# A change to a kernel

A Trainium2 kernel in raw Bass. Each change is traced through the code before it is run; then its result is given, and at the end why.

## The inputs

From the reference program:

~~~python
D_MODEL = 1024
BATCH = 1
SEQ = 512
DEPTH = 1
DEC_BATCH = 8
DEC_SEQ = 8
PAST_LEN = 4096
PAGE_SIZE = 128
RET_HEADS = 4
RET_DK = 128
RET_DV = 128
GLA_HEADS = 4
GLA_DK = 64
GLA_DV = 128
GLA_GATE_RANK = 16
GLA_GATE_NORM = 16.0
CHUNK = 64
ROPE_BASE = 10000.0
N_EXPERTS = 64
TOP_K = 8
N_GROUPS = 8
TOPK_GROUPS = 4
EXPERT_FF = 256
SHARED_FF = 256
ROUTED_SCALE = 2.5
MOE_BLOCK = 128
EPS = 1e-6
RET_QK_W = RET_HEADS * RET_DK
RET_V_W = RET_HEADS * RET_DV
GLA_QK_W = GLA_HEADS * GLA_DK
GLA_V_W = GLA_HEADS * GLA_DV
MIX_W = RET_V_W + GLA_V_W
IN_WIDTHS = (RET_QK_W, RET_QK_W, RET_V_W, RET_V_W,
             GLA_QK_W, GLA_QK_W, GLA_V_W, GLA_V_W, GLA_GATE_RANK)
IN_W = sum(IN_WIDTHS)
IN_SPLITS = tuple(int(s) for s in np.cumsum(IN_WIDTHS)[:-1])
kernel_name = "hybrid_retention_gla_moe_step"
_drawn_inputs = setup_inputs
def setup_inputs(seed: int = 0) -> dict:
    key = jax.random.key(seed)
    ks = jax.random.split(key, 32)
    f32 = jnp.float32
    def nrm(k, shape, scale):
        return jax.random.normal(k, shape, f32) * scale
    L = DEPTH
    D = D_MODEL
    return {
        "x_prompt": nrm(ks[0], (BATCH, SEQ, D), 1.0),
        "x_sample": nrm(ks[1], (DEC_BATCH, DEC_SEQ, D), 1.0),
        "state_ret": nrm(ks[2], (L, DEC_BATCH, RET_HEADS, RET_DK, RET_DV), 0.5),
        "state_gla": nrm(ks[3], (L, DEC_BATCH, GLA_HEADS, GLA_DK, GLA_DV), 1.0),
        "c_prompt": nrm(ks[4], (BATCH, D), 1.0),
        "c_sample": nrm(ks[5], (DEC_BATCH, D), 1.0),
        "w_ada": nrm(ks[6], (L, D, 6 * D), 0.2 * D ** -0.5),
        "b_ada": nrm(ks[7], (L, 6 * D), 0.02),
        "norm_pre_mix": 1.0 + nrm(ks[8], (L, D), 0.05),
        "norm_post_mix": 1.0 + nrm(ks[9], (L, D), 0.05),
        "norm_pre_ffn": 1.0 + nrm(ks[10], (L, D), 0.05),
        "norm_post_ffn": 1.0 + nrm(ks[11], (L, D), 0.05),
        "w_in": nrm(ks[12], (L, D, IN_W), D ** -0.5),
        "gla_gate_up": nrm(ks[13], (L, GLA_GATE_RANK, GLA_QK_W), GLA_GATE_RANK ** -0.5),
        "gla_gate_bias": nrm(ks[14], (L, GLA_QK_W), 0.1),
        "ret_norm_w": 1.0 + nrm(ks[15], (L, RET_HEADS, RET_DV), 0.05),
        "ret_norm_b": nrm(ks[16], (L, RET_HEADS, RET_DV), 0.02),
        "gla_norm_w": 1.0 + nrm(ks[17], (L, GLA_HEADS, GLA_DV), 0.05),
        "w_out": nrm(ks[18], (L, MIX_W, D), MIX_W ** -0.5),
        "w_router": nrm(ks[19], (L, D, N_EXPERTS), D ** -0.5),
        "router_bias": nrm(ks[20], (L, N_EXPERTS), 0.01),
        "w_exp_gate": nrm(ks[21], (L, N_EXPERTS, D, EXPERT_FF), D ** -0.5),
        "w_exp_up": nrm(ks[22], (L, N_EXPERTS, D, EXPERT_FF), D ** -0.5),
        "w_exp_down": nrm(ks[23], (L, N_EXPERTS, EXPERT_FF, D), EXPERT_FF ** -0.5),
        "w_sh_gate": nrm(ks[24], (L, D, SHARED_FF), D ** -0.5),
        "w_sh_up": nrm(ks[25], (L, D, SHARED_FF), D ** -0.5),
        "w_sh_down": nrm(ks[26], (L, SHARED_FF, D), SHARED_FF ** -0.5),
    }
def setup_inputs(seed=0):
    import zlib
    import numpy as np
    out = dict(_drawn_inputs(seed))
    spreads = {}
    factors = {'norm_post_mix': 6.328,
     'norm_pre_ffn': 2.808,
     'norm_post_ffn': 8.0,
     'ret_norm_w': 6.888,
     'ret_norm_b': 8.0,
     'gla_norm_w': 5.802}
    for name, (base, spread) in spreads.items():
        noise = np.random.default_rng([zlib.crc32(name.encode()), seed]).standard_normal(out[name].shape)
        drawn = base * np.exp(spread * noise) if base else spread * noise
        out[name] = jnp.asarray(drawn.astype(out[name].dtype))
    for name, factor in factors.items():
        out[name] = (out[name] * factor).astype(out[name].dtype)
    return out
~~~

## The kernel

This version passes the check below. Parts that the changes do not touch are left out, as marked.

~~~python
import concourse.bass as bass
from concourse import mybir
from concourse.alu_op_type import AluOpType as ALU
from contextlib import ExitStack
import numpy as np
F32 = mybir.dt.float32
F32R = mybir.dt.float32r
BF16 = mybir.dt.bfloat16
I32 = mybir.dt.int32
U32 = mybir.dt.uint32
ACT = mybir.ActivationFunctionType
AX = mybir.AxisListType
P = 128
D = 1024
KT = D // P
SEQ, SB, SS = 512, 8, 8
NS = SB * SS
N = SEQ + NS
PT = SEQ // P
NT = PT + 1
ROWS = [P] * PT + [NS]
# ... lines 22 to 32 left out
IN_W = C_GA + RANK
C_GO = C_GQ
E, G, TOPK, TOPG, FF = 64, 8, 8, 4, 256
FK = FF // P
# ... lines 37 to 39 left out
NCOND = 1 + SB
GAMMA = [1.0 - 2.0 ** (-5.0 - h) for h in range(H)]
EMPTY = 8192.0
FAR = 1.0e6
# ... lines 44 to 50 stand in the diff
AHEAD = 5
GATHER_AHEAD = 4
SPLIT = 6
PART = SPLIT // 2
INFO = 6
# ... lines 56 to 73 left out
WORK0 = PROJ0 + NT * IN_W
# ... lines 75 to 77 left out
RING_AT = [WORK0, ST0]
GU_AT = [WORK0, ST0, PROJ0, PROJ0 + NT * D]
W_COLS = (2 * KT * FF, FK * D)
# ... lines 81 to 110 left out
    half = DK // 2
# ... lines 112 to 136 left out
def hybrid_step(nc, x_prompt, x_sample, state_ret, state_gla, c_prompt, c_sample, w_ada, b_ada, norm_pre_mix,
# ... lines 138 to 141 left out
    with ctx:
        def sb(name, shape, dt=F32):
            return ctx.enter_context(nc.sbuf_tensor(name, shape, dt))
        def sem(name):
            return ctx.enter_context(nc.semaphore(name))
        def over_arena(name, at, shape, dt=F32R):
# ... lines 148 to 161 left out
        w_gu = [over_arena(f"w_gu{n}", at, [P, 2, KT, FF], F32) for n, at in enumerate(GU_AT)]
        POS0 = PROJ0 + 10 * D
        pos_tab = over_arena("pos_tab", POS0, [P, MAXC * ECOL * NT], BF16)
        OH0 = POS0 + MAXC * ECOL * NT // 2
        onehot = over_arena("onehot", OH0, [P, 2, NT, T], BF16)
        XT0 = OH0 + NT * T
        xT_hi = over_arena("xT_hi", XT0, [P, 2, 2, PART * T])
        xT_lo = over_arena("xT_lo", XT0 + 2 * SPLIT * T, [P, 2, 2, PART * T])
        info_tab = over_arena("info_tab", _consts["dret_s"][0], [P, ECOL * NT * INFO], BF16)
        arena = ctx.enter_context(nc.sbuf_tensor("arena", [P, ARENA_W], F32))
        def region(at, *dims, rows=P, start=0):
            n = int(np.prod(dims))
            v = arena[start:start + rows, at:at + n]
            if len(dims) == 2:
                return v.rearrange("p (a b) -> p a b", a=dims[0])
            if len(dims) == 3:
                return v.rearrange("p (a b c) -> p a b c", a=dims[0], b=dims[1])
            if len(dims) == 4:
                return v.rearrange("p (a b c d) -> p a b c d", a=dims[0], b=dims[1], c=dims[2])
            return v
        def K(name, rows=P):
            o, n = _consts[name]
            return arena[0:rows, o:o + n]
        ident = K("ident")
        proj = region(PROJ0, NT, IN_W)
        hT = region(HT0, KT, N)
# ... lines 188 to 219 left out
        PR_OFF = [0, 512, 896, 1152]
# ... lines 221 to 241 left out
        shared = region(PROJ0 + 5 * D, NT, D)
        x_raw = region(XT0 + 4 * SPLIT * T, 2, 2, T)
        HB0 = XT0 + 4 * SPLIT * T + 4 * T
        h2_buf = region(HB0, 2, D)
        w_sh = region(MOD0, KT, 2 * FF)
        w_sh_down_buf = region(MOD0 + KT * 2 * FF, FK, D)
        assert HB0 + 2 * D <= WORK0
        w_router_buf = sb("w_router_buf", [P, KT, E])
        r_bias = sb("r_bias", [P, E])
        small_at = [_consts["dret"][0]]
        def small(*dims, rows=P):
            at = small_at[0]
# ... lines 254 to 256 left out
        scores, sel, sel2, zeros = small(NT, E), small(E), small(E), small(E)
# ... lines 258 to 260 left out
        taken, taken_far = small(NT, E), small(NT, E)
        weight = region(_consts["dret_s"][0] + 1008, NT, E)
        weight_left = region(_consts["dret_s"][0] + 1008 + NT * E, NT, E)
        assert 1008 + 2 * NT * E <= _consts["seq_rows"][0] - _consts["dret_s"][0]
        wsum = small(4)
        blocks_e = small(4, rows=E)
        in_reach = small(P, rows=E)
        rowf = small(5, P, rows=1)
        tab = region(_consts["before"][0] + P, 4, P, rows=1).bitcast(I32)
        act_rows = region(MOD0 + 2 * FK * D + 4 * FK * T, 2, FF)
        silu_g = region(MOD0 + 2 * FK * D + 4 * FK * T + 2 * FF, 2, FF)
        w_dn = [region(a + W_COLS[0], FK, D) for a in RING_AT]
        x_rows = region(HB0, 2, D)
# ... lines 274 to 281 stand in the diff
        row_idx = sb("row_idx", [P, U], I32)
        slot_w = sb("slot_w", [P, U])
        ranks_low = [region(GU_AT[t % 3 if t < 3 else t - 3], 4, D) for t in range(NT)]
        ranks_mid = [region(a, 2, D) for a in (ST0 + D, WORK0 + D, WORK0 + W_COLS[0] + W_COLS[1], HT0, WORK0 + W_COLS[0])]
        ranks_high = [region(a, 2, D) for a in (ST0 + W_COLS[0], MOD0, MOD0 + 2 * D, _consts["dret"][0], HB0)]
        ffn_sum = [region(a, D) for a in (HB0 + 2 * D, POS0, _consts["dret_s"][0], WORK0, ST0)]
        assert HB0 + 3 * D <= WORK0 and POS0 + D <= XT0
        sq2 = region(WORK0 + 8 * D, D)
        bcg2 = [region(WORK0 + 9 * D, D), region(HT0 + 3 * D, D)]
        ps = ctx.enter_context(nc.psum_tensor("ps", [P, 8, 512], F32))
        s_const = sem("consts_in")
        s_cond = sem("cond_in")
        s_rows = sem("rows_in")
# ... lines 295 to 368 left out
        s_mt = sem("mix_transposed")
        s_mte = sem("mixT_ready")
        s_wout = sem("w_out_in")
        s_wo = sem("mix_psum")
        s_q1 = sem("mix_square_sum")
        s_r1 = sem("mix_rstd")
        s_x1 = sem("x1_ready")
# ... lines 376 to 378 left out
        s_h2d = [sem("h2_stored0"), sem("h2_stored1")]
        s_h2t = sem("h2_transposed")
        s_h2T = sem("h2T_ready")
        s_lg = sem("logits")
        s_sig = sem("router_scores")
        s_tk = sem("experts_taken")
        s_pos = sem("positions_block_ends_and_table_psum")
        s_blk = sem("block_counts_and_blocks_in_reach")
        s_tab = sem("table_ready")
        s_sgu = sem("shared_gate_up")
        s_ssi = sem("shared_silu")
        s_sm = sem("shared_act")
        s_sht = sem("shared_actT_psum")
        s_shte = sem("shared_actT")
        s_sy = sem("shared_psum")
        s_sye = sem("shared_ready")
        s_wgu = [sem(f"w_gate_up_in{b}") for b in range(U)]
        s_wdn = [sem(f"w_down_in{r}") for r in range(RING)]
# ... lines 397 to 403 left out
        s_xt = sem("xT_psum")
        s_xth = sem("xT_high_ready")
# ... lines 406 to 423 left out
        s_yb = [sem(f"rank_rows_in{t}") for t in range(NT)]
        s_add = sem("combined")
        s_q3 = sem("ffn_square_sum")
        s_r3 = sem("ffn_rstd")
# ... lines 428 to 434 stand in the diff
            return a_prompt[0, t * P:(t + 1) * P, :] if t < PT else a_sample.rearrange("b s d -> (b s) d")
        def last_turn(eng):
            return eng.value_load(tab[0:1, 3, 0:1], min_val=-(-MIN_BLOCKS // U) - 1, max_val=-(-MAX_BLOCKS // U) - 1)
        @block.sync
        def _(sp):
# ... lines 440 to 451 left out
            sp.dma_start(mod1_bias.rearrange("p c n -> p (c n)"), b_ada[0:1, 0:2 * D]).then_inc(s_rows, 16)
            sp.dma_start(norm_mix, norm_pre_mix[0:1, :].broadcast_to([P, D])).then_inc(s_rows, 16)
# ... lines 454 to 465 left out
            sp.dma_start(gate_bias[:, :], gla_gate_bias[0:1, :].broadcast_to([P, GK_W])).then_inc(s_small, 16)
            sp.dma_start(w_router_buf[:, :, :], w_router[0].rearrange("(p k) e -> p k e", k=KT)).then_inc(s_small, 16)
            sp.dma_start(r_bias[:, :], router_bias[0:1, :].broadcast_to([P, E])).then_inc(s_small, 16)
# ... lines 469 to 476 left out
            sp.dma_start(mod2_bias.rearrange("p c n -> p (c n)"), b_ada[0:1, 2 * D:6 * D]).then_inc(s_rows, 16)
            for at, w in ((0, norm_post_mix), (2, norm_pre_ffn), (3, norm_post_ffn)):
                sp.dma_start(mod2[:, 2 * at:2 * at + 2].rearrange("p c n -> p (c n)"),
                             w[0:1, :].broadcast_to([NCOND, D])).then_inc(s_rows, 16)
# ... lines 481 to 493 left out
            for n, w in enumerate((ret_norm_w, ret_norm_b, gla_norm_w)):
                sp.dma_start(head_w[:, n], w.rearrange("a h v -> a (h v)").broadcast_to([P, RET_W])).then_inc(s_small, 16)
# ... lines 496 to 511 left out
            sp.dma_start(bc2[:, 0:3].rearrange("p c d -> p (c d)"), mod_rows[0:1, 0:3 * D].broadcast_to([P, 3 * D])).then_inc(s_bc2, 16)
            def load_x_again(t):
                if t >= 2:
                    sp.wait_ge(s_x1, t - 1)
                sp.dma_start(x_buf[0:ROWS[t], t % 2], tok_rows(x_prompt, x_sample, t)).then_inc(s_x[t % 2], 16)
            def store_h2(t):
                sp.wait_ge(s_h2, t + 1)
                sp.dma_start(h2_rows[t * P:t * P + ROWS[t], :], h2_buf[0:ROWS[t], t % 2]).then_inc(s_h2d[t % 2], 16)
            load_x_again(0)
            load_x_again(1)
            for n, w in enumerate((w_sh_gate, w_sh_up)):
                sp.dma_start(w_sh[:, :, n * FF:(n + 1) * FF],
                             w[0].rearrange("(p k) f -> p k f", k=KT)).then_inc(s_rows, 16)
            sp.dma_start(w_sh_down_buf, w_sh_down[0].rearrange("(p k) d -> p k d", k=FK)).then_inc(s_rows, 16)
# ... lines 526 to 535 left out
            for b in range(SB):
                sp.dma_start(bc2[b * SS:(b + 1) * SS, 3:6].rearrange("p c d -> p (c d)"),
                             mod_rows[1 + b:2 + b, 0:3 * D].broadcast_to([SS, 3 * D])).then_inc(s_bc2, 16)
# ... lines 539 to 543 left out
            def load_gate_up(j, b, wait):
                e = sp.value_load(tab[0:1, 2, bass.ds(j, 1)] if not isinstance(j, int) else tab[0:1, 2, j:j + 1],
                                  min_val=0, max_val=E - 1)
                if wait:
                    sp.wait_ge(s_gu, j - U + 1)
                gate = w_exp_gate[0, bass.ds(e, 1)].rearrange("a (p k) f -> (a p) k f", k=KT)
                up = w_exp_up[0, bass.ds(e, 1)].rearrange("a (p k) f -> (a p) k f", k=KT)
                sp.dma_start(w_gu[b][:, 0], gate).then_inc(s_wgu[b], 16)
                sp.dma_start(w_gu[b][:, 1], up).then_inc(s_wgu[b], 16)
            def load_down(j, b, wait):
                e = sp.value_load(tab[0:1, 2, bass.ds(j, 1)] if not isinstance(j, int) else tab[0:1, 2, j:j + 1],
                                  min_val=0, max_val=E - 1)
                if wait:
                    sp.wait_ge(s_dlo, j - RING + 1)
                down = w_exp_down[0, bass.ds(e, 1)].rearrange("a (p k) d -> (a p) k d", k=FK)
# ... lines 559 to 569 stand in the diff
            for rows, buf in kept(N, shared):
                sp.dma_start(rows, buf).then_inc(s_mst, 16)
            sp.wait_ge(s_mst, 32 + 64)
            load_gate_up(3, 3, False)
            sp.dma_start(bcg2[0], mod_rows[0:1, 3 * D:4 * D].broadcast_to([P, D])).then_inc(s_bcg, 16)
            for b in range(SB):
                sp.dma_start(bcg2[1][b * SS:(b + 1) * SS], mod_rows[1 + b:2 + b, 3 * D:4 * D].broadcast_to([SS, D])).then_inc(s_bcg, 16)
# ... lines 577 to 619 left out
            def step(ins):
                steps[0] += 1
                ins.then_inc(s_g, 1)
                g.wait_ge(s_g, steps[0])
# ... lines 624 to 688 left out
        def _(a):
            steps = [0]
            def step(ins):
                steps[0] += 1
                ins.then_inc(s_a, 1)
                a.wait_ge(s_a, steps[0])
# ... lines 695 to 733 left out
            def projected(g):
                for t in range(NT):
                    a.wait_ge(s_pj, g * NT + (t + 1))
                    a.activation(proj[0:ROWS[t], t, bass.ds(g * GW, GW)], ps[0:ROWS[t], t, 0:GW],
                                 ACT.Copy).then_inc(s_pj_ev, 1)
# ... lines 739 to 745 left out
            for t in range(NT):
                R = ROWS[t]
                for half in range(2):
                    a.wait_ge(s_rtr, 2 * t + half + 1)
                    a.activation(qkT[:, 4 * half:4 * half + 4, t * P:t * P + R],
                                 ps[:, (2 * t + half) % 4].rearrange("p (k r) -> p k r", k=4)[:, :, 0:R],
                                 ACT.Copy).then_inc(s_qkT, 1)
            for h in range(H):
                a.wait_ge(s_ro, h + 1)
                a.activation(proj[:, 0:PT, C_RQ + h * DV:C_RQ + (h + 1) * DV],
                             ps[:, 6 + h % 2].rearrange("p (t v) -> p t v", t=PT), ACT.Copy).then_inc(s_roe, 1)
                a.wait_ge(s_rso, h + 1)
                a.activation(proj[0:NS, PT, C_RQ + h * DV:C_RQ + (h + 1) * DV], ps[0:NS, 2, 0:DV],
                             ACT.Copy).then_inc(s_rsoe, 1)
            a.wait_ge(s_rst, 1)
            a.activation(ret_out, ps[:, 0].rearrange("p (h v) -> p h v", h=H), ACT.Copy).then_inc(s_rste, 1)
# ... lines 762 to 781 left out
            for t in range(NT):
                R = ROWS[t]
                for n in range(2):
# ... lines 785 to 787 left out
                    a.activation(glT[:, :, n, 0:R], ps[:, 3 + n].rearrange("p (k r) -> p k r", k=4)[:, 0:3, 0:R],
                                 ACT.Copy).then_inc(s_gte, 1)
# ... lines 790 to 802 left out
                a.activation(proj[0:R, t, C_GG:C_GG + RET_W], proj[0:R, t, C_GG:C_GG + RET_W], ACT.Silu).then_inc(s_ng, 1)
            for t in range(NT):
                R = ROWS[t]
                for half in range(2):
                    a.wait_ge(s_mt, 2 * t + half + 1)
                    a.activation(hT[:, 4 * half:4 * half + 4, t * P:t * P + R],
                                 ps[:, 4 + half].rearrange("p (k r) -> p k r", k=4)[:, :, 0:R],
                                 ACT.Copy).then_inc(s_mte, 1)
            def mix_squares(t):
                R = ROWS[t]
                a.wait_ge(s_wo, t + 1)
# ... lines 814 to 817 left out
            def x1_squares(t):
                R = ROWS[t]
                a.wait_ge(s_q1, t + 1)
                a.wait_ge(s_x1, t + 1)
                a.activation(sq_junk2[0:R], x1[0:R, t], ACT.Square, accum_out=ss[0:R, 2, t:t + 1]).then_inc(s_q2, 1)
            def h2T_part(t):
                R = ROWS[t]
                for half in range(2):
                    a.wait_ge(s_h2t, 2 * t + half + 1)
# ... lines 827 to 867 stand in the diff
            def x_high(j, b):
                a.wait_ge(s_xt, j + 1)
                a.activation(xT_hi[:, b % 2], ps[:, 4:6, 0:PART * T], ACT.Copy).then_inc(s_xth, 1)
                a.activation(x_raw[:, b % 2], ps[:, 4:6, PART * T:(PART + 1) * T], ACT.Copy).then_inc(s_xtr, 1)
            def gate_up_high(j, b, part, turns):
                a.wait_ge(s_wgu[b % U], 32 * turns)
                if not (isinstance(j, int) and j < RING):
                    a.wait_ge(s_gu, j - RING + 1)
                ks = slice(part * PART, (part + 1) * PART)
                a.activation(gu_hi[b % RING][:, :, ks], w_gu[b % U][:, :, ks], ACT.Copy).then_inc(s_ghi, 1)
            def down_high(j, b, turns):
                a.wait_ge(s_wdn[b % RING], 16 * (turns * 2 + (b % U // RING - 1)))
# ... lines 880 to 891 stand in the diff
            down_high(0, 0, 1)
            gate_up_high(2, 2, 0, 1)
            def turn(i, is_last):
# ... lines 895 to 919 left out
        def _(v):
            steps = [0]
            def step(ins):
                steps[0] += 1
                ins.then_inc(s_v, 1)
                v.wait_ge(s_v, steps[0])
            def mark(ins, s, k):
                ins.then_inc(s, 1)
                v.wait_ge(s, k)
            def hT_low_part(t):
                R = ROWS[t]
                for half in range(2):
                    v.wait_ge(s_hT, 2 * t + half + 1)
                    at = (slice(None), slice(4 * half, 4 * half + 4), slice(t * P, t * P + R))
                    v.tensor_tensor(hT_lo[at], ps[:, 5 + (2 * t + half) % 3].rearrange("p (k r) -> p k r", k=4)[:, :, 0:R],
                                    hT_hi[at].bitcast(F32), ALU.subtract).then_inc(s_hTl, 1)
            def low_part(g, b):
                v.wait_ge(s_whi, g + 1)
                v.tensor_tensor(w_lo[b][:, :, :], w_in_buf, w_hi[b][:, :, :].bitcast(F32), ALU.subtract).then_inc(s_wlo, 1)
# ... lines 939 to 954 left out
            v.wait_ge(s_rows, 32)
# ... lines 956 to 966 left out
            def mod_fold(n):
                one = (0.0, None, 1.0, 0.0)[n // 2]
                v.wait_ge(s_mod, n + 2)
                v.wait_ge(s_rows, 16 * 6)
# ... lines 971 to 1151 left out
            def residual(t):
# ... lines 1153 to 1161 left out
                mark(v.tensor_tensor(x1[0:R, t], x1[0:R, t], x_buf[0:R, t % 2], ALU.add), s_x1, t + 1)
                v.wait_ge(s_r2, t + 1)
                if t >= 2:
                    v.wait_ge(s_h2t, 2 * (t - 1))
                    v.wait_ge(s_h2d[t % 2], 16 * (t // 2))
                tmp = bc2_tmp[0:R]
                step(v.scalar_tensor_tensor(out=tmp, in0=x1[0:R, t], scalar=rstd[0:R, 2, t:t + 1], in1=bc2[0:R, o + 2],
                                            op0=ALU.mult, op1=ALU.mult))
# ... lines 1170 to 1181 stand in the diff
                for n in range(G):
                    step(v.max(out=top8[0:R, n], in_=se[:, n * 8:(n + 1) * 8]))
                step(v.tensor_tensor(gsc[0:R, TOPG:], top8[0:R, :, 0], top8[0:R, :, 1], ALU.add))
                step(v.max(out=m8[0:R], in_=gsc[0:R]))
                step(v.match_replace(out=gsc2[0:R], in_to_replace=m8[0:R], in_values=gsc[0:R], imm_value=-1.0e30))
                step(v.tensor_tensor(gsc2[0:R, TOPG:], gsc2[0:R, TOPG:], gsc[0:R, TOPG:], ALU.not_equal))
                gm = gsc2[0:R, TOPG:].unsqueeze(2).broadcast_to([R, G, E // G])
                se3 = se.rearrange("p (g n) -> p g n", g=G)
                step(v.tensor_tensor(se3, se3, gm, ALU.mult))
                step(v.tensor_scalar(gsc2[0:R, TOPG:], gsc2[0:R, TOPG:], 1.0e30, -1.0e30, ALU.mult, ALU.add))
                step(v.tensor_tensor(se3, se3, gm, ALU.add))
                step(v.max(out=m8[0:R], in_=se))
                step(v.match_replace(out=sel2[0:R], in_to_replace=m8[0:R], in_values=se, imm_value=-3.0e38))
                tk = taken[0:R, t]
                step(v.tensor_tensor(tk, sel2[0:R], se, ALU.not_equal))
                step(v.tensor_tensor(sel2[0:R], sc, tk, ALU.mult))
                step(v.tensor_reduce(wsum[0:R, 0:1], sel2[0:R], AX.X, ALU.add))
                step(v.reciprocal(wsum[0:R, 1:2], wsum[0:R, 0:1]))
                step(v.tensor_scalar(weight[0:R, t], sel2[0:R], wsum[0:R, 1:2], SCALE, ALU.mult, ALU.mult))
                step(v.tensor_tensor_scan(sel2[0:R], tk, zeros[0:R], 0.0, ALU.add, ALU.add))
                mark(v.tensor_scalar(inf[0:R, 0:E, t, 2], sel2[0:R], -1.0, None, ALU.add), s_tk, t + 1)
            for t in range(NT):
                for i in ((0, 1), (2, 3), (4, 5), (6, 7), ())[t]:
# ... lines 1205 to 1254 stand in the diff
                e = v.value_load(tab[0:1, 1, bass.ds(j, 1)] if not isinstance(j, int) else tab[0:1, 1, j:j + 1],
                                 min_val=0, max_val=E * NT * INFO)
                v.tensor_copy(info[:, b % 2], info_tab[:, bass.ds(e, NT * INFO)]).then_inc(s_oh, 1)
                v.tensor_tensor(onehot[:, b % 2], K("slot_of").unsqueeze(1).broadcast_to([P, NT, T]),
                                pos_tab[:, bass.ds(col, NT)].unsqueeze(2).broadcast_to([P, NT, T]),
                                ALU.is_equal).then_inc(s_oh, 1)
            def slot_info(j, b):
                v.wait_ge(s_info, j + 1)
                at = INFO * j if isinstance(j, int) else j * INFO
                v.tensor_copy(slot_info_kept[0:T, bass.ds(at, INFO)], ps[0:T, 7, 0:INFO]).then_inc(s_kept, 1)
                v.wait_ge(s_kept, j + 1)
                v.scalar_tensor_tensor(out=token_idx[0:T, b:b + 1], in0=slot_info_kept[0:T, bass.ds(at, 1)], scalar=EMPTY,
                                       in1=ps[0:T, 7, 1:2], op0=ALU.add, op1=ALU.add).then_inc(s_idx, 1)
            def row_and_weight(j, b):
                v.wait_ge(s_idx, j + 1)
                at = INFO * j if isinstance(j, int) else j * INFO
                v.tensor_reduce(slot_w[0:T, b:b + 1], slot_info_kept[0:T, bass.ds(at + 3, 3)], AX.X, ALU.add).then_inc(s_wt, 1)
                v.scalar_tensor_tensor(out=row_idx[0:T, b:b + 1], in0=slot_info_kept[0:T, bass.ds(at + 2, 1)], scalar=float(N),
                                       in1=token_idx[0:T, b:b + 1], op0=ALU.mult, op1=ALU.add).then_inc(s_wt, 1)
            def act(j, b):
                v.wait_ge(s_si, j + 1)
                v.tensor_tensor(act_rows[0:T, b % 2].rearrange("q (k p) -> q k p", k=FK),
                                silu_g[0:T, b % 2].rearrange("q (p k) -> q k p", k=FK),
                                ps[0:T, b % 2, FF:2 * FF].rearrange("q (p k) -> q k p", k=FK), ALU.mult).then_inc(s_act, 1)
            def act_T(j, b):
# ... lines 1280 to 1283 left out
                v.tensor_tensor(actT_lo[:, b % 2], raw, actT_hi[:, b % 2].bitcast(F32), ALU.subtract).then_inc(s_ate, 1)
            def down_low(j, b):
                v.wait_ge(s_dhi, j + 1)
                v.tensor_tensor(down_lo[:, :, :], w_dn[b % RING], down_hi[:, :, :].bitcast(F32), ALU.subtract).then_inc(s_dlo, 1)
            def gate_up_low(j, b, part):
                v.wait_ge(s_ghi, j * 2 + (part + 1))
                ks = slice(part * PART, (part + 1) * PART)
                v.tensor_tensor(gu_lo[b % U][:, :, ks], w_gu[b % U][:, :, ks], gu_hi[b % RING][:, :, ks].bitcast(F32),
                                ALU.subtract).then_inc(s_glo, 1)
            def x_low(j, b):
# ... lines 1294 to 1309 stand in the diff
            act_T(0, 0)
            slots(U, U)
            x_low(1, 1)
            down_low(0, 0)
            slot_info(U, 0)
            gate_up_low(2, 2, 0)
# ... lines 1316 to 1371 left out
        def _(pe):
# ... lines 1373 to 1383 left out
            pe.wait_ge(s_rows, 32)
# ... lines 1385 to 1471 left out
            for h in range(H):
# ... lines 1473 to 1489 left out
                for I in range(PT):
                    for J in range(I + 1):
                        at = PR_OFF[J] + (I - J) * P
# ... lines 1493 to 1618 left out
            def out_half(t, half):
                if half == 0:
# ... lines 1621 to 1623 left out
                    if t >= 2:
                        pe.wait_ge(s_x1, t - 1)
                for k in range(KT):
                    o = pe.matmul(ps[0:ROWS[t], 2 * (t % 2) + half], hT[:, k, t * P:t * P + ROWS[t]],
                                  w_out_buf[:, k, half * 512:half * 512 + 512], start=(k == 0), stop=(k == KT - 1))
                if half:
                    o.then_inc(s_wo, 1)
# ... lines 1631 to 1651 stand in the diff
            out_half(0, 0)
            out_half(0, 1)
            state_mm(0)
# ... lines 1655 to 1664 left out
            pe.wait_ge(s_mte, 2 * NT)
            state_mm(5)
            pe.wait_ge(s_gkve, 5)
# ... lines 1668 to 1732 stand in the diff
                    pe.wait_ge(s_idx, j)
                    pe.wait_ge(s_kept, j)
                for t in range(NT):
                    o = pe.matmul(ps[0:T, 7, 0:INFO], onehot[:, b % 2, t], info[:, b % 2, t * INFO:(t + 1) * INFO],
                                  start=(t == 0), stop=(t == NT - 1))
                o.then_inc(s_info, 1)
            def x_transposed(i, b):
                pe.wait_ge(s_xg[b % 2], 16 * (i * (U // 2) + (b // 2 + 1)))
                for k in range(KT):
                    bank, at = (k // PART, k % PART) if k < SPLIT else (k - SPLIT, PART)
                    o = pe.transpose(ps[:, 4 + bank, at * T:(at + 1) * T], x_rows[0:T, b % 2, k * P:(k + 1) * P],
                                     ident[0:T, 0:T])
                o.then_inc(s_xt, 1)
# ... lines 1746 to 1766 left out
            def down_mm(j, b):
# ... lines 1768 to 1770 left out
                for half in range(2):
                    for k in range(FK):
                        for n, (x, w) in enumerate(((actT_hi, down_hi), (actT_hi, down_lo), (actT_lo, down_hi))):
# ... lines 1774 to 1783 stand in the diff
            slot_info(U, U)
            def turn(i, is_last):
                for b in range(U):
                    if not is_last or b + 1 < U:
                        gate_up_mm(i * U + (b + 1), b + 1)
                    if not is_last or b + 2 < U:
                        x_transposed(i, b + 2)
# ... lines 1791 to 1825 left out
~~~

## The check

Each version is built for the chip and then run in the instruction-level simulator with its race detector on. The run must end, and the outputs must be finite and agree with the reference within bounds. A version can fail by a data race, a semaphore race, a deadlock, NaN or inf, wrong values, a read of memory that it has not written, or a refusal by the build. The simulator fills memory that was never written with NaN and refuses most reads of bytes that still belong to an earlier tile.

## Change 1, to the kernel above

~~~diff
--- before.py
+++ after.py
@@ -44,7 +44,7 @@
 T = 112
 MAXC = -(-N // T)
 MAX_BLOCKS = E + N * TOPK // T
-MIN_BLOCKS = -(-N * TOPK // T)
+MIN_BLOCKS = E
 ECOL = E + 1
 U = 4
 RING = 2
@@ -274,8 +274,10 @@
         y_rows = region(_consts["dret"][0], 2, D)
         sh_act = region(XT0, NT, FF)
         sh_silu = region(XT0 + NT * FF, 2, FF)
-        sh_actT = region(XT0 + (NT + 2) * FF, NT, FK, P)
-        assert (2 * NT + 2) * FF <= HB0 - XT0
+        sh_actT = [region(at, FK, P) for at in [HB0 + 2 * D + t * FF for t in range(PT)] + [XT0 + SPLIT // 2 * T]]
+        assert HB0 + 2 * D + PT * FF <= WORK0 and (NT + 2) * FF <= HB0 - XT0
+        chunk_at = sb("chunk_at", [P, MAXC])
+        chunks_used = sb("chunks_used", [E, MAXC])
         info = sb("info", [P, 2, NT * INFO], BF16)
         slot_info_kept = sb("slot_info_kept", [P, INFO * (MAX_BLOCKS + U)])
         token_idx = sb("token_idx", [P, U], I32)
@@ -428,7 +430,10 @@
         s_fin = sem("out_ready")
         s_out = sem("outputs_stored")
         GS_BANK, GO_BANK = (5, 0), (7, 1)
-        SY_BANK = (0, 6)
+        SY_BANK = (0, 2)
+        SGU_BANK = (5, 3)
+        RT_BANK = (4, 4, 4, 2, 4)
+        SHT_BANK = (6, 7, 6, 6, 5)
         GKV_BANK = (6, 6, 6, 6, 6, 5, 5, 5)
         block = ctx.enter_context(nc.Block())
         def tok_rows(a_prompt, a_sample, t):
@@ -559,11 +564,13 @@
                 sp.dma_start(w_dn[b % RING], down).then_inc(s_wdn[b % RING], 16)
             for rows, buf in kept(0, x1):
                 sp.dma_start(rows, buf).then_inc(s_mst, 16)
+            sp.wait_ge(s_wo, NT)
+            for n, w in enumerate((w_exp_gate, w_exp_up)):
+                sp.dma_start(w_gu[0][:, n], w[0, 0:1].rearrange("a (p k) f -> (a p) k f", k=KT)).then_inc(s_wgu[0], 16)
+            sp.dma_start(w_dn[0], w_exp_down[0, 0:1].rearrange("a (p k) d -> (a p) k d", k=FK)).then_inc(s_wdn[0], 16)
             sp.wait_ge(s_tab, 1)
-            sp.wait_ge(s_wo, NT)
-            for j in range(RING):
-                load_gate_up(j, j, False)
-                load_down(j, j, False)
+            load_gate_up(1, 1, False)
+            load_down(1, 1, False)
             sp.wait_ge(s_mst, 32 + 32)
             load_gate_up(2, 2, False)
             sp.wait_ge(s_sye, NT)
@@ -827,41 +834,41 @@
                     a.activation(hT[:, 4 * half:4 * half + 4, t * P:t * P + R],
                                  ps[:, 6 + half].rearrange("p (k r) -> p k r", k=4)[:, :, 0:R],
                                  ACT.Copy).then_inc(s_h2T, 1)
+            def router_sigmoid(t):
+                R = ROWS[t]
+                a.wait_ge(s_lg, t + 1)
+                a.activation(scores[0:R, t], ps[0:R, RT_BANK[t], t * E:(t + 1) * E], ACT.Sigmoid).then_inc(s_sig, 1)
             def shared_silu(t):
                 R = ROWS[t]
-                a.wait_ge(s_lg, t + 1)
-                a.activation(scores[0:R, t], ps[0:R, 6, 0:E], ACT.Sigmoid).then_inc(s_sig, 1)
                 a.wait_ge(s_sgu, t + 1)
                 if t >= 2:
                     a.wait_ge(s_sm, t - 1)
-                a.activation(sh_silu[0:R, t % 2], ps[0:R, 4 + t % 2, 0:FF], ACT.Silu).then_inc(s_ssi, 1)
+                a.activation(sh_silu[0:R, t % 2], ps[0:R, SGU_BANK[t % 2], 0:FF], ACT.Silu).then_inc(s_ssi, 1)
+            def shared_T(t):
+                R = ROWS[t]
+                a.wait_ge(s_sht, t + 1)
+                a.activation(sh_actT[t][:, :, 0:R], ps[:, SHT_BANK[t], 0:FK * P].rearrange("p (k r) -> p k r", k=FK)[:, :, 0:R],
+                             ACT.Copy).then_inc(s_shte, 1)
+            def shared_out(t):
+                R = ROWS[t]
+                a.wait_ge(s_sy, t + 1)
+                a.activation(shared[0:R, t].rearrange("p (c n) -> p c n", c=2), ps[0:R, SY_BANK[t % 2]:SY_BANK[t % 2] + 2],
+                             ACT.Copy).then_inc(s_sye, 1)
             for t in range(NT):
                 mix_squares(t)
                 if t >= 2:
                     h2T_part(t - 2)
                 x1_squares(t)
-                if t >= 3:
-                    shared_silu(t - 3)
+                if t in (2, 3):
+                    router_sigmoid(t - 2)
+            router_sigmoid(2)
+            h2T_part(3)
+            shared_silu(0)
+            router_sigmoid(3)
+            h2T_part(4)
+            router_sigmoid(4)
+            shared_silu(1)
             shared_silu(2)
-            h2T_part(3)
-            shared_silu(3)
-            h2T_part(4)
-            shared_silu(4)
-            def shared_T(t):
-                R = ROWS[t]
-                a.wait_ge(s_sht, t + 1)
-                a.activation(sh_actT[:, t, :, 0:R], ps[:, 2 + t % 2, 0:FK * P].rearrange("p (k r) -> p k r", k=FK)[:, :, 0:R],
-                             ACT.Copy).then_inc(s_shte, 1)
-            def shared_out(t):
-                R = ROWS[t]
-                a.wait_ge(s_sy, t + 1)
-                a.activation(shared[0:R, t].rearrange("p (c n) -> p c n", c=2), ps[0:R, SY_BANK[t % 2]:SY_BANK[t % 2] + 2],
-                             ACT.Copy).then_inc(s_sye, 1)
-            shared_T(0)
-            for t in range(1, NT):
-                shared_T(t)
-                shared_out(t - 1)
-            shared_out(NT - 1)
             def silu(j, b):
                 a.wait_ge(s_gu, j + 1)
                 a.activation(silu_g[0:T, b % 2], ps[0:T, b % 2, 0:FF], ACT.Silu).then_inc(s_si, 1)
@@ -880,12 +887,22 @@
                 if not (isinstance(j, int) and j < 1):
                     a.wait_ge(s_y, j)
                 a.activation(down_hi[:, :, :], w_dn[b % RING], ACT.Copy).then_inc(s_dhi, 1)
-            a.wait_ge(s_tab, 1)
-            a.wait_ge(s_sye, NT)
             gate_up_high(0, 0, 0, 1)
+            shared_T(0)
+            shared_T(1)
+            shared_out(0)
             gate_up_high(0, 0, 1, 1)
+            shared_out(1)
+            shared_T(2)
+            shared_out(2)
+            shared_silu(3)
+            shared_silu(4)
+            shared_T(3)
+            shared_T(4)
+            gate_up_high(1, 1, 0, 1)
+            shared_out(3)
             x_high(0, 0)
-            gate_up_high(1, 1, 0, 1)
+            shared_out(4)
             silu(0, 0)
             gate_up_high(1, 1, 1, 1)
             x_high(1, 1)
@@ -1170,12 +1187,14 @@
                 mark(v.tensor_tensor(h2_buf[0:R, t % 2].rearrange("q (k p) -> q k p", k=KT),
                                      tmp.rearrange("q (p k) -> q k p", k=KT),
                                      bc2[0:R, o + 1].rearrange("q (p k) -> q k p", k=KT), ALU.add), s_h2, t + 1)
-            def route(t):
+            def shared_act(t):
                 R = ROWS[t]
                 v.wait_ge(s_ssi, t + 1)
                 mark(v.tensor_tensor(sh_act[0:R, t].rearrange("q (k p) -> q k p", k=FK),
                                      sh_silu[0:R, t % 2].rearrange("q (p k) -> q k p", k=FK),
-                                     ps[0:R, 4 + t % 2, FF:2 * FF].rearrange("q (p k) -> q k p", k=FK), ALU.mult), s_sm, t + 1)
+                                     ps[0:R, SGU_BANK[t % 2], FF:2 * FF].rearrange("q (p k) -> q k p", k=FK), ALU.mult), s_sm, t + 1)
+            def route(t):
+                R = ROWS[t]
                 v.wait_ge(s_sig, t + 1)
                 sc, se = scores[0:R, t], sel[0:R]
                 step(v.tensor_tensor(se, sc, r_bias[0:R], ALU.add))
@@ -1205,50 +1224,55 @@
                     state_step(i)
                     if i + 1 < 2 * H:
                         v_of_state(i + 1)
+                if t == 1:
+                    v.wait_ge(s_mt, 2 * NT)
+                    step(v.memset(pos_tab[:, :], -FAR))
+                    for c in range(MAXC):
+                        step(v.memset(chunk_at[:, c:c + 1], -float(c * T)))
                 residual(t)
-                if t >= 3:
-                    route(t - 3)
-            for t in range(2, NT):
-                route(t)
+                if t in (2, 3):
+                    route(t - 2)
+            route(2)
+            shared_act(0)
+            route(3)
+            shared_act(1)
+            route(4)
+            shared_act(2)
             piece = [inf[:, 0:E, :, 3 + c].rearrange("p e t -> p t e") for c in range(3)]
+            step(v.tensor_scalar(taken_far[:, :, :], taken[:, :, :], FAR, -FAR, ALU.mult, ALU.add))
             step(v.tensor_copy(piece[0], weight[:, :, :]))
             step(v.tensor_tensor(weight_left[:, :, :], weight[:, :, :], piece[0], ALU.subtract))
-            step(v.tensor_copy(piece[1], weight_left[:, :, :]))
-            step(v.tensor_tensor(piece[2], weight_left[:, :, :], piece[1], ALU.subtract))
-            pt = pos_tab[:, :].rearrange("p (c e t) -> p c e t", c=MAXC, e=ECOL)
-            step(v.memset(pos_tab[:, :], -FAR))
-            step(v.tensor_scalar(taken_far[:, :, :], taken[:, :, :], FAR, -FAR, ALU.mult, ALU.add))
             v.wait_ge(s_pos, 1)
+            cnt, nb = blocks_e[:, 0:1], blocks_e[:, 1:2]
+            step(v.tensor_copy(cnt, ps[0:E, 4, NT * E:NT * E + 1]))
+            step(v.tensor_scalar(chunks_used[:, 1:], chunk_at[0:E, 1:], cnt, 0.0, ALU.add, ALU.is_gt))
+            step(v.tensor_reduce(nb, chunks_used[:, 1:], AX.X, ALU.add))
+            mark(v.tensor_scalar(nb, nb, 1.0, None, ALU.add), s_blk, 1)
             step(v.tensor_tensor(taken_far[:, :, :], taken_far[:, :, :],
                                  ps[:, 4, 0:NT * E].rearrange("p (t e) -> p t e", t=NT), ALU.add))
-            for c in range(MAXC):
-                step(v.tensor_scalar(pt[:, c, 0:E, :].rearrange("p e t -> p t e"), taken_far[:, :, :], -float(c * T), None, ALU.add))
-            cnt, nb = blocks_e[:, 0:1], blocks_e[:, 1:2]
-            step(v.tensor_copy(cnt, ps[0:E, 5, 0:1]))
-            step(v.tensor_scalar(nb, cnt, 0.0, None, ALU.is_gt))
-            for c in range(1, MAXC):
-                o = v.scalar_tensor_tensor(out=nb, in0=cnt, scalar=float(c * T), in1=nb, op0=ALU.is_gt, op1=ALU.add)
-                if c < MAXC - 1:
-                    step(o)
-                else:
-                    mark(o, s_blk, 1)
+            pt = pos_tab[:, :].rearrange("p (c e t) -> p c e t", c=MAXC, e=ECOL)
+            step(v.tensor_copy(piece[1], weight_left[:, :, :]))
             v.wait_ge(s_pos, 2)
-            step(v.tensor_copy(blocks_e[:, 2:3], ps[0:E, 5, 8:9]))
+            step(v.tensor_copy(blocks_e[:, 2:3], ps[0:E, 7, 300:301]))
             mark(v.tensor_scalar(in_reach[:, :], K("count", E), blocks_e[:, 2:3], None, ALU.is_ge), s_blk, 2)
+            for t in range(NT):
+                step(v.tensor_tensor(pt[:, :, 0:E, t], taken_far[:, t].unsqueeze(1).broadcast_to([P, MAXC, E]),
+                                     chunk_at[:, :].unsqueeze(2).broadcast_to([P, MAXC, E]), ALU.add))
             v.wait_ge(s_pos, 3)
             e_row, c_row, n_row = rowf[:, 0], rowf[:, 1], rowf[:, 2]
-            step(v.tensor_copy(e_row, ps[0:1, 3, 0:P]))
-            step(v.tensor_tensor(c_row, K("count", 1), ps[0:1, 3, P:2 * P], ALU.subtract))
+            step(v.tensor_copy(e_row, ps[0:1, 7, 0:P]))
+            step(v.tensor_tensor(c_row, K("count", 1), ps[0:1, 7, P:2 * P], ALU.subtract))
             step(v.tensor_scalar(c_row, c_row, float(MAXC - 1), None, ALU.min))
             step(v.scalar_tensor_tensor(out=c_row, in0=c_row, scalar=float(ECOL), in1=e_row, op0=ALU.mult, op1=ALU.add))
             step(v.tensor_scalar(tab[:, 0], c_row, float(NT), None, ALU.mult))
             step(v.tensor_scalar(tab[:, 1], e_row, float(NT * INFO), None, ALU.mult))
             step(v.tensor_scalar(tab[:, 2], e_row, float(E - 1), None, ALU.min))
-            step(v.tensor_copy(rowf[:, 3, 0:1], ps[0:1, 3, 2 * P:2 * P + 1]))
+            step(v.tensor_copy(rowf[:, 3, 0:1], ps[0:1, 7, 2 * P:2 * P + 1]))
             step(v.tensor_scalar(n_row, K("count", 1), float(U), rowf[:, 3, 0:1], ALU.mult, ALU.is_lt))
             step(v.tensor_reduce(rowf[:, 4, 0:1], n_row, AX.X, ALU.add))
             step(v.tensor_scalar(rowf[:, 4, 0:1], rowf[:, 4, 0:1], -1.0, None, ALU.add))
             mark(v.tensor_copy(tab[:, 3, 0:1], rowf[:, 4, 0:1]), s_tab, 1)
+            step(v.tensor_tensor(piece[2], weight_left[:, :, :], piece[1], ALU.subtract))
             def slots(j, b):
                 col = v.value_load(tab[0:1, 0, bass.ds(j, 1)] if not isinstance(j, int) else tab[0:1, 0, j:j + 1],
                                    min_val=0, max_val=(MAXC * ECOL - 1) * NT)
@@ -1294,16 +1318,20 @@
                 v.wait_ge(s_xth, j + 1)
                 v.wait_ge(s_xtr, j + 1)
                 v.tensor_tensor(xT_lo[:, b % 2], ps[:, 4:6, 0:PART * T], xT_hi[:, b % 2].bitcast(F32), ALU.subtract).then_inc(s_xtl, 1)
-            v.wait_ge(s_sye, NT)
-            v.wait_ge(s_h2d[0], 48)
-            v.wait_ge(s_h2d[1], 32)
-            for j in range(U):
-                slots(j, j)
-                slot_info(j, j)
+            slots(0, 0)
+            gate_up_low(0, 0, 0)
+            slot_info(0, 0)
+            shared_act(3)
+            slots(1, 1)
+            gate_up_low(0, 0, 1)
+            slot_info(1, 1)
+            shared_act(4)
+            slots(2, 2)
+            slot_info(2, 2)
             row_and_weight(0, 0)
-            gate_up_low(0, 0, 0)
-            gate_up_low(0, 0, 1)
             x_low(0, 0)
+            slots(3, 3)
+            slot_info(3, 3)
             gate_up_low(1, 1, 0)
             act(0, 0)
             gate_up_low(1, 1, 1)
@@ -1631,21 +1659,46 @@
             def h2_transposed(t):
                 pe.wait_ge(s_h2, t + 1)
                 transpose_rows(lambda k: h2_buf[0:ROWS[t], t % 2, k * P:(k + 1) * P], t, 6, s_h2t, s_h2T, 2)
-            def router_and_shared(t):
+            def router(t):
                 R = ROWS[t]
                 pe.wait_ge(s_h2T, 2 * t + 2)
-                if t < NT - 2:
-                    pe.wait_ge(s_h2T, 2 * t + 4 if t < 2 else 2 * t + 2)
-                if t:
+                if t in (1, 2):
                     pe.wait_ge(s_sig, t)
+                elif t == 3:
+                    pe.wait_ge(s_x1, 4)
+                elif t == 4:
+                    pe.wait_ge(s_sig, 3)
                 for k in range(KT):
-                    o = pe.matmul(ps[0:R, 6, 0:E], hT[:, k, t * P:t * P + R], w_router_buf[:, k, :], start=(k == 0), stop=(k == KT - 1))
+                    o = pe.matmul(ps[0:R, RT_BANK[t], t * E:(t + 1) * E], hT[:, k, t * P:t * P + R], w_router_buf[:, k, :],
+                                  start=(k == 0), stop=(k == KT - 1))
                 o.then_inc(s_lg, 1)
+            def shared_gate_up(t):
+                R = ROWS[t]
                 if t >= 2:
                     pe.wait_ge(s_sm, t - 1)
                 for k in range(KT):
-                    o = pe.matmul(ps[0:R, 4 + t % 2], hT[:, k, t * P:t * P + R], w_sh[:, k], start=(k == 0), stop=(k == KT - 1))
+                    o = pe.matmul(ps[0:R, SGU_BANK[t % 2]], hT[:, k, t * P:t * P + R], w_sh[:, k], start=(k == 0), stop=(k == KT - 1))
                 o.then_inc(s_sgu, 1)
+            def shared_transposed(t):
+                R = ROWS[t]
+                pe.wait_ge(s_sm, t + 1)
+                if t == 2:
+                    pe.wait_ge(s_shte, 1)
+                elif t == 3:
+                    pe.wait_ge(s_shte, 3)
+                for k in range(FK):
+                    o = pe.transpose(ps[:, SHT_BANK[t], k * P:k * P + R], sh_act[0:R, t, k * P:(k + 1) * P], ident[0:R, 0:R])
+                o.then_inc(s_sht, 1)
+            def shared_down(t):
+                R = ROWS[t]
+                pe.wait_ge(s_shte, t + 1)
+                if t >= 2:
+                    pe.wait_ge(s_sye, t - 1)
+                for half in range(2):
+                    for k in range(FK):
+                        o = pe.matmul(ps[0:R, SY_BANK[t % 2] + half], sh_actT[t][:, k, 0:R],
+                                      w_sh_down_buf[:, k, half * 512:half * 512 + 512], start=(k == 0), stop=(k == FK - 1))
+                o.then_inc(s_sy, 1)
             for t in range(3):
                 mixed_transposed(t)
             pe.wait_ge(s_wout, 16)
@@ -1668,65 +1721,50 @@
             h2_transposed(0)
             out_half(3, 0)
             state_mm(6)
+            router(0)
             out_half(3, 1)
             h2_transposed(1)
             state_mm(7)
-            pe.wait_ge(s_rows, 16 * 9)
-            router_and_shared(0)
             out_half(4, 0)
+            router(1)
             out_half(4, 1)
             pe.wait_ge(s_gkve, 2 * H)
-            pe.wait_ge(s_sig, 1)
             h2_transposed(2)
-            router_and_shared(1)
-            router_and_shared(2)
-            pe.wait_ge(s_sig, 3)
+            pe.wait_ge(s_rows, 16 * 9)
+            shared_gate_up(0)
+            router(2)
             h2_transposed(3)
-            router_and_shared(3)
-            pe.wait_ge(s_sig, 4)
+            pe.wait_ge(s_h2T, 8)
+            router(3)
             h2_transposed(4)
-            router_and_shared(4)
-            def shared_transposed(t):
-                R = ROWS[t]
-                pe.wait_ge(s_sm, t + 1)
-                if t >= 2:
-                    pe.wait_ge(s_shte, t - 1)
-                for k in range(FK):
-                    o = pe.transpose(ps[:, 2 + t % 2, k * P:k * P + R], sh_act[0:R, t, k * P:(k + 1) * P], ident[0:R, 0:R])
-                o.then_inc(s_sht, 1)
-            def shared_down(t):
-                R = ROWS[t]
-                pe.wait_ge(s_shte, t + 1)
-                if t >= 2:
-                    pe.wait_ge(s_sye, t - 1)
-                for half in range(2):
-                    for k in range(FK):
-                        o = pe.matmul(ps[0:R, SY_BANK[t % 2] + half], sh_actT[:, t, k, 0:R],
-                                      w_sh_down_buf[:, k, half * 512:half * 512 + 512], start=(k == 0), stop=(k == FK - 1))
-                o.then_inc(s_sy, 1)
+            shared_gate_up(1)
+            router(4)
+            shared_gate_up(2)
+            pe.wait_ge(s_h2T, 2 * NT)
+            shared_transposed(0)
+            shared_transposed(1)
+            pe.wait_ge(s_x1, NT)
+            shared_down(0)
             pe.wait_ge(s_sig, NT)
-            shared_transposed(0)
-            for t in range(1, NT):
-                shared_transposed(t)
-                if t < NT - 1:
-                    shared_down(t - 1)
             pe.wait_ge(s_tk, NT)
             for t in range(NT):
                 for u in range(t):
                     pe.matmul(ps[:, 4, t * E:(t + 1) * E], K("ones"), taken[:, u], start=(u == 0), stop=False)
                 pe.matmul(ps[:, 4, t * E:(t + 1) * E], K("before"), taken[:, t], start=(t == 0), stop=True)
             for t in range(NT):
-                o = pe.matmul(ps[0:E, 5, 0:1], taken[:, t], K("ones")[:, 0:1], start=(t == 0), stop=(t == NT - 1))
+                o = pe.matmul(ps[0:E, 4, NT * E:NT * E + 1], taken[:, t], K("ones")[:, 0:1], start=(t == 0), stop=(t == NT - 1))
             o.then_inc(s_pos, 1)
-            shared_down(NT - 2)
+            shared_down(1)
             pe.wait_ge(s_blk, 1)
-            pe.matmul(ps[0:E, 5, 8:9], K("upto", E), blocks_e[:, 1:2], start=True, stop=True).then_inc(s_pos, 1)
-            pe.wait_ge(s_shte, NT)
+            pe.matmul(ps[0:E, 7, 300:301], K("upto", E), blocks_e[:, 1:2], start=True, stop=True).then_inc(s_pos, 1)
+            shared_transposed(2)
+            shared_down(2)
             pe.wait_ge(s_blk, 2)
-            pe.matmul(ps[0:1, 3, 0:P], K("ones", E)[:, 0:1], in_reach, start=True, stop=True)
-            pe.matmul(ps[0:1, 3, P:2 * P], blocks_e[:, 1:2], in_reach, start=True, stop=True)
-            pe.matmul(ps[0:1, 3, 2 * P:2 * P + 1], blocks_e[:, 1:2], K("ones", E)[:, 0:1], start=True, stop=True).then_inc(s_pos, 1)
-            shared_down(NT - 1)
+            pe.matmul(ps[0:1, 7, 0:P], K("ones", E)[:, 0:1], in_reach, start=True, stop=True)
+            pe.matmul(ps[0:1, 7, P:2 * P], blocks_e[:, 1:2], in_reach, start=True, stop=True)
+            pe.matmul(ps[0:1, 7, 2 * P:2 * P + 1], blocks_e[:, 1:2], K("ones", E)[:, 0:1], start=True, stop=True).then_inc(s_pos, 1)
+            pe.wait_ge(s_sye, 2)
+            shared_gate_up(3)
             def slot_info(j, b):
                 pe.wait_ge(s_oh, j * 2 + 2)
                 if not (isinstance(j, int) and j < 1):
@@ -1774,10 +1812,18 @@
                             o = pe.matmul(ps[0:T, 2 + half], x[:, b % 2, k], w[:, k, half * 512:half * 512 + 512],
                                           start=(k == 0 and n == 0), stop=(k == FK - 1 and n == 2))
                 o.then_inc(s_y, 1)
+            slot_info(0, 0)
+            shared_gate_up(4)
+            slot_info(1, 1)
+            shared_transposed(3)
+            shared_transposed(4)
+            shared_down(3)
+            slot_info(2, 2)
+            pe.wait_ge(s_shte, NT)
+            x_transposed(0, 0)
+            shared_down(4)
+            slot_info(3, 3)
             pe.wait_ge(s_sye, NT)
-            for j in range(U):
-                slot_info(j, j)
-            x_transposed(0, 0)
             gate_up_mm(0, 0)
             act_transposed(0, 0)
             x_transposed(0, 1)
~~~

### Trace

1. Hunks in order.
 - `MIN_BLOCKS = E` alters the bound in `last_turn`.
 - `sh_actT` becomes five separate regions; `chunk_at` and `chunks_used` are new.
 - `SY_BANK` becomes (0, 2); `SGU_BANK`, `RT_BANK`, `SHT_BANK` are new.
 - SP: expert 0 is loaded into `w_gu[0]` and `w_dn[0]` before `s_tab`.
 - ACT: router sigmoid is split from shared silu; `shared_T` and `shared_out` interleave with the first expert's work; waits on `s_tab` and `s_sye` go.
 - DVE: `shared_act` is split from `route`; the `pos_tab` memset moves early; block counting is rewritten; waits on `s_sye` and `s_h2d` go.
 - PE: router, gate/up, transposes and down are reordered, with `slot_info` and `x_transposed(0, 0)` among them.

2. Block counts. T=112 and MAXC=ceil(576/112)=6. `chunk_at` column c holds -112c, so `chunks_used` is cnt-112c > 0 for c=1..5; their sum plus 1 gives at least one block per expert. The total lies between 64 and 64+41=105, and 105 < 128 columns of `count`. Does `min_val` fit? 64/4-1=15, and at least 64 blocks give 16 turns, last index 15. Block 0 therefore always belongs to expert 0, so the table-free load of expert 0 names the right weights. Closed by `v.tensor_scalar(nb, nb, 1.0, None, ALU.add)`.

3. Expert 0 load. `s_wgu[0]` gets 32 and `s_wdn[0]` gets 16, which are the values `gate_up_high(0, 0, 0, 1)` and `down_high(0, 0, 1)` await. The waits are for full counts, which the Trainium skill requires of a DMA. The destination is WORK0 onward, guarded by `sp.wait_ge(s_wo, NT)`. The other tenants of WORK0 are in left-out lines, so nothing more is claimed.

4. Early `pos_tab` memset. POS0 is PROJ0+10240 and the table takes 975 words. In `proj` (row tile of 3600 words) that lies in tiles 2 and 3. `v.wait_ge(s_mt, 2 * NT)` says all mix transposes of those tiles have completed, as the skill states that matmuls complete in program order. The bytes later read are all set by this memset and the `pt` additions. The `chunk_at` memsets precede `chunks_used` on the same engine with `step` waits. Closed for the printed readers.

5. PSUM for the router. Bank 4: `router(1)` waits `s_sig` 1, `router(2)` waits 2, `router(4)` waits 3, so ACT has left the bank each time. Bank 2 for `router(3)` waits `s_x1` 4, after tile 3's output in banks 2 and 3 is consumed. The position sums reuse bank 4 after `s_sig` NT; the count column 320 is beyond 5*64. Each group finishes before the next starts, so a cleared zero region costs nothing.

6. PSUM for the shared expert.
 - `shared_gate_up(2)` in bank 5 waits `s_sm` 1; `(3)` in bank 3 waits `s_sm` 2 and `s_sye` 2; `(4)` in bank 5 waits `s_sm` 3.
 - `shared_down(0)` in banks 0, 1 follows `s_x1` NT. `shared_down(1)` in 2, 3 follows `s_sig` NT and, through `s_shte` 2, `s_sm` 2.
 - Bank 7 holds transpose 1, then cells 300 and 0..256; `s_shte` 2 precedes the first of them. `slot_info(0, 0)` awaits `s_oh` 2, which DVE reaches after its table reads.
 - `shared_transposed(4)` in bank 5 awaits `s_sm` 5. `x_transposed(0, 0)` in banks 4, 5 awaits `s_shte` NT, so ACT has left bank 5.
 No bank conflict appears.

7. Can the queues lock? ACT meets `shared_silu(4)` only after PE's `slot_info(0, 0)`, which needs DVE `slots(0, 0)`, which precedes `gate_up_low(0, 0, 0)`. DVE's `gate_up_low(0, 0, 1)` needs ACT's second half, which follows `shared_out(0)`; PE supplies that from `shared_down(0)`. `shared_act(4)` needs silu 4, whose PE group precedes `slot_info(1, 1)`. `shared_T(4)` then needs `s_sm` 5. No printed cycle.

8. New `sh_actT` addresses, tiles 0..3. XT0 = PROJ0+11775 and HB0 = PROJ0+14911. The regions run 16959..17983, under WORK0 at 18000. They cover GLA value columns of `proj` tile 4; could the state still need those? `shared_T(0)` follows `shared_act(0)` on DVE, after all eight state steps, and PE's `state_mm` calls precede the shared transposes in an in-order engine. The row gathers use only HB0..HB0+2D, just below. These four close.

9. `sh_actT[4]` is at `XT0 + SPLIT // 2 * T`, which is XT0+336, FK*P=256 words: XT0+336..592. It overlaps `sh_act[1]` (256..512) and `sh_act[2]` (512..768). `shared_T(4)` awaits `s_sht` 5, after transposes 1 and 2 completed, so overwriting them is safe.

10. Which other tenant? `xT_hi` is `[P, 2, 2, PART * T]` at XT0, with PART*T=336. Buffer 0 covers XT0+0..672, buffer 1 covers 672..1344. So `sh_actT[4]` lies wholly inside buffer 0, in its second half. Does the write of buffer 0 wait for the last read of `sh_actT[4]`?
 The reader is PE's `shared_down(4)`, whose matmuls take `sh_actT[t][:, k, 0:R]` as the stationary operand. PE order is `pe.wait_ge(s_shte, NT)`, `x_transposed(0, 0)`, `shared_down(4)`.
 The writer is ACT's `a.activation(xT_hi[:, b % 2], ps[:, 4:6, 0:PART * T], ACT.Copy)` for b=0. Its wait is `a.wait_ge(s_xt, j + 1)`, that is `s_xt` 1, raised by the last transpose of `x_transposed(0, 0)`, before `shared_down(4)` runs.

11. Does any ACT item in front of `x_high(0, 0)` imply `shared_down(4)` is finished? The list is `shared_T(4)`, `gate_up_high(1, 1, 0, 1)`, `shared_out(3)`, `x_high(0, 0)`, `shared_out(4)`. `shared_out(3)` awaits `s_sy` 4, the down matmuls of tile 3. Only `shared_out(4)` awaits `s_sy` 5, and it comes after the write. PE's waits in `shared_down(4)` are `s_shte` 5 and `s_sye` 3, neither tied to `x_high`. PE's later `s_sye` NT is behind the read. Nothing orders the ACT write and the PE reads; each starts once `x_transposed(0, 0)` is through. The Trainium skill's architecture page says engines run in parallel with only semaphores between them, and calls unsynchronised access to the same memory a hazard.

12. Extent: tile 4 reads 64 columns per k, at XT0+336..400 and 464..528; ACT writes all 672 words on all partitions. The overlap is real bytes. `over_arena` is left out, but `x_raw` and HB0 size these buffers in the same arena words.

13. Remaining places. `x_low(0, 0)` writes from XT0+1344 over `sh_silu`, but follows `shared_act(4)` on DVE. The removed `s_h2d` waits ordered the gather against h2 stores; the gather's own waits are left out, so this stays unjudged. `silu(0, 0)` writes in the area of `w_sh_down_buf`, after `shared_out(4)` on ACT and after PE's `s_sye` NT; it closes.

14. Ranking. The unordered write of `xT_hi` buffer 0 against the read of `sh_actT[4]` exists on every schedule, and a race detector should meet it; wrong tile-4 values would be only its consequence. No printed deadlock or build refusal comes before it. The forecast is a data race in SBUF at `shared_down(4)` against `x_high(0, 0)`.

Verdict before the run: it fails with a data race (chance of passing: 4 in 100).

### Result

The version failed with a data race.

~~~text
RaceCondition: Single-core race (core 0)
WRITE(xT_hi) without proper synchronization with prior op READ(arena) which is PE instruction #2271, but this WRITE is only synchronized with PE instructions through #2270.
Prior Instruction I-5177 :  PE Matmult wait:S[shared_ready]>=3 out=[dt.float32@ps_set:[[4096, 64], [1, 512]]] in=[dt.float32@arena_set+9504:[[51056, 128], [1, 512]], dt.float32@arena_set+23663:[[51056, 128], [1, 64]]] start_tensor_calc=True stop_tensor_calc=False tile_size=(128, 64) tile_position=(0, 0) 
Current Instruction I-1331 : ACT Activation wait:S[xT_psum]>=1 out=[dt.float32r@xT_hi_set:[[1344, 128], [1, 672]]] in=[dt.float32@ps_set+2048:[[4096, 128], [512, 2], [1, 336]], 0, 1, 0] func=ActivationFunctionType.Copy  update:S[xT_high_ready]++1
~~~

## Trying a fix

Steps 10 and 11 found this. Matmult #2271, waiting `shared_ready` >= 3 and reading 64 columns at arena+23663, is the first of `shared_down(4)`; the activation waiting `xT_psum` >= 1 is `x_high(0, 0)`. Placing `shared_out(4)`, which awaits `s_sy` 5, first supplies the order.

~~~diff
--- before.py
+++ after.py
@@ -902,6 +902,6 @@
             gate_up_high(1, 1, 0, 1)
             shared_out(3)
+            shared_out(4)
             x_high(0, 0)
-            shared_out(4)
             silu(0, 0)
             gate_up_high(1, 1, 1, 1)
~~~

`shared_out(4)` waits for the last matmul of `shared_down(4)`, so the later write of `xT_hi` follows every read of `sh_actT[4]`. That matmul group needs `s_shte` 5 and `s_sye` 3, both raised earlier on ACT, so no cycle arises; `slot_info(3, 3)`, reached on DVE after `x_low(0, 0)`, comes later on PE. Counts and space stay unchanged. The remaining risk is a hidden race over regions or waits in left-out lines. Chance of passing: 84 in 100.

The patched version passed the check.

The pass confirms that the swap orders the write of `xT_hi` behind the reads of `sh_actT[4]`; no run tested the change's other hunks alone, and the patched version was not run on a chip. The patch cures the fault, since `shared_out(4)` waits for that down group. It gives up the overlap of `x_high(0, 0)` with `shared_down(4)`, and no line of the change. By the printed code, moving `shared_down(4)` in front of `x_transposed(0, 0)` on PE would also supply the order, since `s_xt` 1 would then come after those reads; that was not run.

## Why change 1 failed

Before the change, PE's `pe.wait_ge(s_sye, NT)` stood before `x_transposed(0, 0)`, and ACT ran `shared_out(NT - 1)` before `x_high(0, 0)`, so every shared read was over. On a chip (not run) a matmul of `shared_down(4)` could, after the change, read x data as activations.

The trace in hindsight. The forecast was right. Steps 10 and 11 decided it. Step 3 is false in "The other tenants of WORK0 are in left-out lines": `ranks_low`, `ffn_sum` and `sq2` are printed at or above WORK0. Step 8's "GLA value columns" is incomplete: by the order of `IN_WIDTHS`, tile-4 columns 2559..3582 also take one key column and 511 of the 512 gate columns. Steps 3, 8 and 13 lean partly on left-out lines. The patched version, which passed, keeps all five `sh_actT` tiles where the change put them, the early expert-0 load and the dropped `s_h2d` waits, so the check met no fault there.

To carry over. When scratch lies in bytes that a later buffer reuses, check that each writer of that buffer is ordered, by its own wait or by what runs ahead of it, after the scratch's last read, not merely after an earlier instruction on the reader's engine.
